# Transformer layer with stick-breaking attention, retention, convolutional FFN and paged decoding

A Trainium2 kernel in Tile, and a series of changes to it. Each change is traced through the code, then its result is given.

Python generators trace the input projections, paged decoding, retention, attention and the feed-forward blocks, and `_weave` interleaves them by their share of work done. TensorE multiplies split high and low F32R parts into PSUM tiles of 2 KiB per partition; ScalarE and VectorE evacuate them, and with Pool scale and normalise; DMAs move weights, pages and scratch tensors. In `attention` each pass of the loop runs `turn`, `av`, `qk` and then a waiting `post`, which normalises one pair of heads through `sb_norm`. Buffers are tagged tiles in pools with a fixed number of slots, and a tile holds its slot from its first write to its last reader. The recorded accesses of tiles order the engines, and the written order of first writes decides which tile of a tag takes a slot next.

## The inputs

The reference program's inputs, by name, type and shape:

~~~text
x_prompt: float32 [1, 2048, 1024]
x_sample: float32 [8, 8, 1024]
cache_k_pages: float32 [1, 160, 128, 8, 64]
cache_v_pages: float32 [1, 160, 128, 8, 64]
page_table: int32 [8, 16]
state_ret: float32 [1, 8, 4, 128, 128]
state_conv: float32 [1, 8, 2, 2816]
c_prompt: float32 [1, 1024]
c_sample: float32 [8, 1024]
w_ada: float32 [1, 1024, 6144]
b_ada: float32 [1, 6144]
norm_mix: float32 [1, 1024]
w_in: float32 [1, 1024, 3584]
ret_gn: float32 [1, 512]
sb_gn: float32 [1, 512]
sb_bias: float32 [1, 8]
w_out: float32 [1, 1024, 1024]
norm_ffn: float32 [1, 1024]
w_up_gate: float32 [1, 1024, 2816]
w_up_val: float32 [1, 1024, 2816]
conv_w: float32 [1, 3, 2816]
conv_b: float32 [1, 2816]
w_down: float32 [1, 2816, 1024]
norm_final: float32 [1024]
~~~

## The kernel

This version passes the check below. Parts that the changes do not touch are left out, as marked.

~~~python
import numpy as np
import concourse.bass as bass
from concourse import mybir
F32 = mybir.dt.float32
F32R = mybir.dt.float32r
I32 = mybir.dt.int32
AF = mybir.ActivationFunctionType
ALU = mybir.AluOpType
PSUM = bass.MemoryType.PSUM
DRAM = bass.MemoryType.DRAM
P = 128
D = 1024
KT = D // P
SEQ = 2048
NB = 4
TB = SEQ // NB
NT = TB // P
DB = 8
DS = 8
NS = DB * DS
HR = 4
HS = 8
DH = 64
IN_W = 3584
DFF = 2816
FT = DFF // P
PAST = 2048
PAGE = 128
NPG = PAST // PAGE
NPHYS = 160
EPS = 1e-6
SCALE = 0.125
RQ, RK, RV, RG, SQ, SK, SV = 0, 512, 1024, 1536, 2048, 2560, 3072
PARTS = [(0, 6), (6, 12), (12, 18), (18, 22)]
def _consts():
# ... lines 36 to 38 left out
    pos = np.concatenate([np.arange(SEQ), np.tile(PAST + np.arange(DS), DB)]).astype(f4)
# ... lines 40 to 46 left out
    def decays(c):
        idx = np.arange(c)
        diff = (idx[None, :] - idx[:, None]).astype(np.float64)
        qd = np.exp((idx + 1)[None, :] * lg[:, None])
        kd = np.exp((c - 1 - idx)[None, :] * lg[:, None])
        pre = np.where(diff[None] >= 0, np.exp(-(idx + 1)[None, :, None] * lg[:, None, None]), 0.0)
        return pre * dks, qd, kd * dks, np.exp(c * lg)
    decp, qdp, kdp, cdp = decays(P)
    decs, qds, kds, cds = decays(DS)
    ident = np.eye(P)
    dect = decp.transpose(1, 0, 2).reshape(P, HR * P)
    qdec = qdp.T
    kdec = kdp.T
    tok = np.arange(NS)
    same = (tok[:, None] // DS) == (tok[None, :] // DS)
    decT = np.zeros((P, HR, NS))
    for h in range(HR):
        decT[:NS, h] = np.where(same, decs[h][tok[:, None] % DS, tok[None, :] % DS], 0.0)
    qdecs = np.zeros((P, HR))
    qdecs[:NS] = qds[:, tok % DS].T
    kdecs = np.zeros((P, HR))
    kdecs[:NS] = kds[:, tok % DS].T
    rowmask = np.zeros((P, DB))
    rowmask[:NS] = (tok[:, None] // DS) == np.arange(DB)[None, :]
    r = np.arange(P)
    rh, rq = (r % 64) // DS, r % DS
    hm8 = (rh[:, None] == np.arange(HS)[None, :]).astype(np.float64)
    m8 = (np.arange(DS)[None, :] < rq[:, None]).astype(np.float64)
    gsum = (rq[:, None] == np.arange(DS)[None, :]).astype(np.float64)
    selb = np.zeros((P, P))
    selb[:HS] = np.arange(HS)[:, None] == rh[None, :]
    bo = np.kron(np.eye(2), np.ones((DH, DH))) / DH
    fold = np.zeros((P, 9))
    for i in range(9):
        fold[i, i] = fold[9 + i, i] = fold[18, i] = 1
    selp = np.zeros((P, P))
    selp[0] = selp[9] = selp[18] = 1
    sels = np.zeros((P, NS))
    for t in range(NS):
        sels[1 + t // DS, t] = sels[10 + t // DS, t] = sels[18, t] = 1
    parts = dict(
        ident=ident, selb=selb, bo=bo, fold=fold, selp=selp, sels=sels,
        hm8=hm8, m8=m8, gsum=gsum, kdec=kdec, kdecs=kdecs, qdec=qdec, qdecs=qdecs, rowmask=rowmask,
        dect=dect, decs=decT.reshape(P, HR * NS),
    )
    off, cols, where = 0, [], {}
    for n, a in parts.items():
        where[n] = (off, a.shape[1])
        cols.append(a)
        off += a.shape[1]
    return rot, np.ascontiguousarray(np.concatenate(cols, 1).astype(f4)), where, [
        [float(v) for v in c] for c in (cdp, cds)
    ]
ROT, CON, WHERE, CDS = _consts()
C_SMALL = WHERE["dect"][0]
class _Stream:
    def __init__(self, gen, total):
        self.gen, self.total, self.got, self.live = gen, float(total), 0.0, True
    def step(self):
        try:
            got = next(self.gen)
        except StopIteration:
            self.live = False
            return True
        if got is None:
            return False
        self.got += got
        return True
def _weave(streams, until=None):
    while any(s.live for s in streams) and (until is None or until.live):
        for s in sorted((s for s in streams if s.live), key=lambda s: s.got / s.total):
            if s.step():
                break
        else:
            raise RuntimeError("streams wait for each other")
def body(tc, I, O):
# ... lines 123 to 126 left out
    def T(pl, shape, dt, tag):
        count[0] += 1
        return pl.tile(shape, dt, tag=tag, name=f"{tag}_{count[0]}")
    def tt(eng, o, a, b, op):
        eng.tensor_tensor(o, a, b, op)
    def f(ap):
        return ap.bitcast(F32)
    def dma(eng, o, i):
        eng.dma_start(f(o) if o.dtype == F32R else o, f(i) if i.dtype == F32R else i)
    def ld(o, i):
        dma(sp, o, i)
    def sv(o, i):
        dma(sp, o, i)
    def split(hi, lo, src, eng=dve):
        act.copy(hi, src)
        tt(eng, lo, src, f(hi), ALU.subtract)
    w_in, w_out = I["w_in"][0], I["w_out"][0]
    w_ug, w_uv, w_dn = I["w_up_gate"][0], I["w_up_val"][0], I["w_down"][0]
# ... lines 145 to 148 left out
    dram_cm = tc.tile_pool(name="dram", bufs=1, space=DRAM)
# ... lines 150 to 170 left out
    cp_cm = tc.tile_pool(name="con", bufs=1)
# ... lines 172 to 174 left out
    c9_cm = tc.tile_pool(name="c9", bufs=1, side="right")
# ... lines 176 to 180 left out
    ld(con, I["con"][:, 0:C_SMALL])
    def cc(n, p=P):
        o, w = WHERE[n]
        return con[:p, o : o + w]
    def load_c(pl, n, p=P):
        o, w = WHERE[n]
        t = T(pl, [p, w], F32, "c_" + n)
        ld(t, I["con"][:p, o : o + w])
        return t
# ... lines 190 to 196 left out
    TILES = [(i, i * P, P) for i in range(NT)]
    V_NM, V_NF, V_CW, V_CB, V_SG = 0, 8, 16, 82, 104
    sm_cm = tc.tile_pool(name="small", bufs=3)
    wraw_cm = tc.tile_pool(name="wraw", bufs=2)
    whl_cm = tc.tile_pool(name="whl", bufs=6)
    wraw, whl, small = wraw_cm.__enter__(), whl_cm.__enter__(), sm_cm.__enter__()
    act_cm = tc.tile_pool(name="act", bufs=1)
    actp = act_cm.__enter__()
    acts = [T(actp, [P, 4, 2, TB + NS], F32R, f"act{i}") for i in range(2)]
    def psum_pools(nd, nz, na):
        cms = [
            tc.tile_pool(name="psd", bufs=nd, space=PSUM, reuse_waits="tile"),
            tc.tile_pool(name="psz", bufs=nz, space=PSUM, reuse_waits="tile"),
        ]
        if na:
            cms.append(tc.tile_pool(name="psa", bufs=na, space=PSUM))
        return cms, [c.__enter__() for c in cms]
    ps_cms, (psd, psz, psa) = psum_pools(4, 3, 1)
    def pd():
        return T(psd, [P, 512], F32, "d")
    def pz():
        return T(psz, [P, 512], F32, "z")
    def w_split(src, a, b, eng=dve):
        hi = T(whl, [P, a * b], F32R, "whl").rearrange("p (a b) -> p a b", a=a)
        lo = T(whl, [P, a * b], F32R, "whl").rearrange("p (a b) -> p a b", a=a)
        split(hi, lo, src, eng)
        return hi, lo
    def w_fm(src, c0):
        raw = T(wraw, [P, 2048], F32, "raw").rearrange("p (a b) -> p a b", a=8)
        ld(raw, src[:, c0 : c0 + 256].rearrange("(k p) c -> p k c", p=P))
        for m in range(2):
            yield w_split(raw[:, :, m * P : (m + 1) * P], 8, P)
    def w_rows(src, r0, n, c0, pl=None):
        for r in range(r0, r0 + n, 4):
            m = min(4, r0 + n - r)
            raw = T(pl or wraw, [P, 2048], F32, "raw").rearrange("p (a b) -> p a b", a=4)
            ld(
                raw[:, :m],
                src[r * P : (r + m) * P, c0 : c0 + 512].rearrange("(k p) c -> p k c", p=P),
            )
            yield r - r0, raw[:, :m]
    def w_tm(src, r0, n, c0):
        for r, raw in w_rows(src, r0, n, c0):
            for q in range(0, raw.shape[1], 2):
                yield r + q, w_split(raw[:, q : q + 2], 2, 512)
    def mm3(ps, s, m, start, stop):
        (sh, sl), (mh, ml) = s, m
        pe.matmul(ps, sh, mh, start=start, stop=False)
        pe.matmul(ps, sh, ml, start=False, stop=False)
        pe.matmul(ps, sl, mh, start=False, stop=stop)
    def tok_mm(ps, x, w, start, stop):
        if isinstance(x, tuple):
            mm3(ps, x, w, start, stop)
        else:
            pe.matmul(ps, x, w[0], start=start, stop=False)
            pe.matmul(ps, x, w[1], start=False, stop=stop)
    def fold(ps, n, pl):
        if n == P:
            return ps
        s = T(pl, [P, 512], F32, "hf")[:n]
        act.copy(s, ps[n : 2 * n])
        tt(dve, s, ps[:n], s, ALU.add)
        return s
    def side_by_side(x):
        return x.rearrange("p c n -> p (c n)")
    def act_rows(k, tile, smp):
        i, o, n = tile
        if i == NT:
            return side_by_side(smp[:, k])
        return acts[k // 4][:, k % 4, 0, o : o + n], acts[k // 4][:, k % 4, 1, o : o + n]
    def chunks(t):
        return [(0, 512)] if t == 512 else [(0, 288), (288, 576)]
    def fm_banks(t):
        return [(pd() if c0 == 0 else pz(), c0, c1) for c0, c1 in chunks(t)]
    def fm_chunk(wt, acts, ps, c0, c1, ks=range(KT)):
        for k in ks:
            a = acts[k // 4][:, k % 4]
            mm3(ps, (wt[0][:, k, :], wt[1][:, k, :]), (a[:, 0, c0:c1], a[:, 1, c0:c1]), k == 0, k == KT - 1)
    def dense_fm(wt, acts, t):
        out = fm_banks(t)
        for k in range(KT):
            a = acts[k // 4][:, k % 4]
            for ps, c0, c1 in out:
                mm3(
                    ps[:, : c1 - c0], (wt[0][:, k, :], wt[1][:, k, :]), (a[:, 0, c0:c1], a[:, 1, c0:c1]),
                    k == 0, k == KT - 1,
                )
        return out
    def by_tile(tiles, k0, n):
        order = [(k, tile) for k in range(k0, k0 + 2) for tile in tiles]
        return sorted(order, key=lambda kt: kt[1]) if k0 == n - 2 else order
# ... lines 288 to 300 left out
    def fm_tiles(src, c0, acts, t, wts):
        if wts:
            yield from enumerate(dense_pair(wts, acts, t, t != 512))
        else:
            for m, wt in enumerate(w_fm(src, c0)):
                yield m, dense_fm(wt, acts, t)
    def rstd_of(ss, n, scale, p=P):
        t = T(small, [P, 8], F32, "rs_a")
        r = T(small, [P, 8], F32, "rs_b")
        pool.tensor_scalar(t[:p, :n], ss, scale, EPS, ALU.mult, ALU.add)
        tt(pool, r[:p, :n], t[:p, :n], nhalf[:p, :n], ALU.pow)
        return r
    def row_rstd(x, junks, p=P):
        ss = T(small, [P, 2], F32, "ss")
        for c, junk in enumerate(junks):
            act.activation(junk[:p, :512], x[:p, c * 512 : (c + 1) * 512], AF.Square, accum_out=ss[:p, c : c + 1])
        return rows_rstd(ss, p)
    def rows_rstd(ss, p=P):
        t = T(small, [P, 1], F32, "sst")
        tt(pool, t[:p], ss[:p, 0:1], ss[:p, 1:2], ALU.add)
        return rstd_of(t[:p], 1, 1.0 / D, p)
    def row_norm(x, out, junk, p=P):
        r = row_rstd(x, [junk[:, :512], junk[:, 512:]], p)
        act.activation(out[:p, :], x[:p, :], AF.Copy, scale=r[:p, 0:1])
    def half_features(x, o, n, kh, A, B, acts, hpool):
        ks = slice(kh * 4, kh * 4 + 4)
        ps = pz()
        for k in range(4):
            pe.transpose(
                ps[:, k * n : (k + 1) * n], x[:n, k * P : (k + 1) * P], ident[:n, :n]
            )
        h = T(hpool, [P, 512], F32, "hf")
        if n == P and kh == 0:
            v = lambda a: a[:, : 4 * n].rearrange("p (k t) -> p k t", k=4)
            cf = lambda a: a[:, ks, 0:1].to_broadcast([P, 4, n])
            tt(dve, v(h), v(ps), cf(A), ALU.mult)
            tt(dve, v(h), v(h), cf(B), ALU.add)
        elif n == P:
            for k in range(4):
                c = slice(k * P, (k + 1) * P)
                act.activation(
                    h[:, c], ps[:, c], AF.Identity, bias=B[:, 4 + k, 0:1], scale=A[:, 4 + k, 0:1]
                )
        else:
            for k in range(4):
                v = lambda a: a[:, k * n : (k + 1) * n].rearrange("p (b t) -> p b t", b=DB)
                cf = lambda a: a[:, kh * 4 + k, 1:9].unsqueeze(2).to_broadcast([P, DB, DS])
                tt(dve, v(h), v(ps), cf(A), ALU.mult)
                tt(dve, v(h), v(h), cf(B), ALU.add)
        hi, lo = acts[:, :, 0, o : o + n], acts[:, :, 1, o : o + n]
        src = h[:, : 4 * n].rearrange("p (k t) -> p k t", k=4)
        act.copy(hi, src)
        tt(pool if n == P and kh else dve, lo, src, f(hi), ALU.subtract)
    def to_features(xs, o, n, A, B, acts, hpool):
        for kh in range(2):
            half_features(xs[kh], o, n, kh, A, B, acts[kh], hpool)
    def sb_norm(o, n, pl, gain, tag):
        m = T(pl, [P, n], F32, tag)
        act.activation(m, o, AF.Square)
        yield
        pb = pz()
        pe.matmul(pb[:, :n], cc("bo"), m, start=True, stop=True)
        dve.tensor_scalar(m, pb[:, :n], EPS, None, ALU.add)
        tt(pool, m, m, nhalf[:, 0:1].to_broadcast([P, n]), ALU.pow)
        yield
        yield
        dve.scalar_tensor_tensor(m, o, gain, m, ALU.mult, ALU.mult)
        return m
    def prep(pl, kp):
        sg = T(pl, [P, D], F32, "hj")[:9]
        act.activation(sg, c9, AF.Sigmoid)
        tt(dve, c9, c9, sg, ALU.mult)
        ps = pz()
        for k in range(KT):
            pe.transpose(ps[:, k * 16 : k * 16 + 9], c9[:, k * P : (k + 1) * P], ident[:9, :9])
        s18 = T(kp, [P, KT, 18], F32R, "s18")
        split(s18[:, :, 0:9], s18[:, :, 9:18], ps[:, : KT * 16].rearrange("p (k s) -> p k s", s=16)[:, :, 0:9])
        return s18
    def vectors(pl):
        rows = T(pl, [108, P], F32, "vrows")
        for nme, o, n in (
            ("norm_mix", V_NM, 8), ("norm_ffn", V_NF, 8), ("conv_w", V_CW, 66),
            ("conv_b", V_CB, 22), ("sb_gn", V_SG, 4),
        ):
            src = I[nme][0]
            if nme == "conv_w":
# ... lines 387 to 390 left out
        ps = pz()
        pe.transpose(ps[:, :108], rows, ident[:108, :108])
        dve.tensor_copy(vecs, ps[:, :108])
    def state_rows(pl):
        ps = pz()
        for half in range(2):
            r = T(pl, [P, 2048], F32, "raw")[:16, : DFF // 2]
            ld(r, I["state_conv"][0].rearrange("b j d -> (b j) d")[:, half * (DFF // 2) : (half + 1) * (DFF // 2)])
            for q in range(FT // 2):
                i = half * (FT // 2) + q
                pe.transpose(ps[:, i * 16 : (i + 1) * 16], r[:, q * P : (q + 1) * P], ident[:16, :16])
        dve.tensor_copy(
            scarry, ps[:, : FT * 16].rearrange("p (i b j) -> p i b j", i=FT, b=DB)
        )
    def ada(pl, s18, js, first=None):
        for j in js:
            ar = T(pl, [P, 512], F32, "ar")[:19]
            if first is not None:
                ps = pd()
                for k0, raw in first.pop(j, None) or w_rows(I["w_ada"][0], 0, KT, j * 512, pl):
                    for q in range(0, 4, 2):
                        w = w_split(raw[:, q : q + 2], 2, 512)
# ... lines 413 to 465 left out
            yield 0.9
    def raw_features(hp, xT):
        for i, o, n in TILES + [(NT, TB, NS)]:
            x = T(hp, [P, D], F32, "hx")
# ... lines 470 to 495 left out
    def in_rows(g, ip, i):
        x = T(ip, [P, D], F32, "vst" if i == 2 else "xt")
        ld(x, xp[g * TB + i * P : g * TB + (i + 1) * P, :])
        r = row_rstd(x, [T(ip, [P, 512], F32, "hf") for _ in range(2)])
        act.activation(x, x, AF.Copy, scale=r[:, 0:1])
        return x[:, :512], x[:, 512:]
    def in_block(g, ip, smp):
# ... lines 503 to 513 left out
        def put(dst, dst_s, st):
            sv(dst.rearrange("c p t -> p c t"), st[:, :, :TB])
            if samp:
                sv(dst_s.rearrange("c p t -> p c t"), st[:, :, TB:])
# ... lines 518 to 577 left out
        def fin_rv(i, n, ps):
            s = T(ip, [P, 512], F32, "hf")
            act.copy(s[:n], ps[:n])
            sv(rv_sc[g][i] if i < NT else rvs_sc, s[:n])
        def fin_rg(i, n, ps):
            s = T(ip, [P, 512], F32, "hf")
            act.activation(s[:n], ps[:n], AF.Sigmoid)
            tt(dve, s[:n], ps[:n], s[:n], ALU.mult)
            tt(pool, s[:n], s[:n], gnm[0][:n], ALU.mult)
            sv(rg_sc[g][i] if i < NT else rgs_sc, s[:n])
        def ret_qk():
            for j2 in range(2):
                for col, sc, ss in ((RQ, rq_sc, rqs_sc), (RK, rk_sc, rks_sc)):
                    for m, outs in fm_tiles(w_in, col + j2 * 256, acts, t, first_in.pop((g, j2, col), None)):
                        h = 2 * j2 + m
                        o = T(ip, [P, t], F32, "kf")
                        for ps, c0, c1 in outs:
                            n = c1 - c0
                            sw = T(ip, [P, 512], F32, "hf")
                            act.copy(sw[0:64, :n], ps[64:128, :n])
                            act.copy(sw[64:128, :n], ps[0:64, :n])
                            tt(dve, o[:, c0:c1], ps[:, :n], rt[:, 0, c0:c1], ALU.mult)
                            tt(pool, sw[:, :n], sw[:, :n], rt[:, 1, c0:c1], ALU.mult)
                            tt(dve, o[:, c0:c1], o[:, c0:c1], sw[:, :n], ALU.add)
                        sv(sc[g][h], o[:, :TB])
                        if samp:
                            sv(ss[h], o[:, TB:])
                        yield cost / 2
        def next_weights():
            col = RQ if g + 1 == NB - 1 else SQ
            first_in[g + 1, 0, col] = list(w_fm(w_in, col))
        def look_ahead():
            if g + 1 < NB:
                for i in range(3):
                    ahead[(g + 1, i)] = in_rows(g + 1, ip, i)
        def stick():
            yield from sb_qk()
            if g == NB - 1:
                look_ahead()
            yield from token_major(SV, fin_v)
            done.add(("in", g))
        def retn():
            yield from ret_qk()
            yield from token_major(RV, fin_rv)
            if g < NB - 1:
                look_ahead()
            yield from token_major(RG, fin_rg, next_weights if g < NB - 1 else None)
            done.add(("ret", g))
        if g == NB - 1:
            yield from retn()
            yield from stick()
        else:
            yield from stick()
            yield from retn()
    def decode(dp):
        pt32 = T(dp, [1, DB * NPG], I32, "ptab")
        ld(pt32, I["page_table"].rearrange("(o b) n -> o (b n)", o=1))
        sbc = T(dp, [HS, 1], F32, "sbc")
        ld(sbc, I["sb_bias"].rearrange("o h -> h o"))
        ps = pz()
        pe.matmul(ps[:, 0:1], cc("selb", HS), sbc, start=True, stop=True)
        bias = T(dp, [P, 2], F32, "dbias")
        dve.tensor_scalar(bias[:, 0:1], ps[:, 0:1], 1.0, None, ALU.mult)
        dve.tensor_scalar(bias[:, 1:2], ps[:, 0:1], -1.0, None, ALU.mult)
        m8 = cc("m8")
        m8n = T(dp, [P, DS], F32, "m8n")
        dve.tensor_scalar(m8n, m8, -1.0, 1.0, ALU.mult, ALU.add)
        while ("in", 0) not in done:
            yield None
        yield 69.0
        qsm = T(dp, [P, 4, 2, NS], F32R, "qsm")
        ksm = T(dp, [P, 4, 2, NS], F32R, "ksm")
        for j in range(4):
            ld(qsm[:, j], qs_sc[j].rearrange("c p t -> p c t"))
            ld(ksm[:, j], ks_sc[j].rearrange("c p t -> p c t"))
        oT = T(dp, [P, 4, NS], F32, "oT")
        loads = []
        def page(src, b, n, tag):
            i = b * NPG + n
            if len(loads) < 8:
                r = sp.value_load(pt32[0:1, i : i + 1], min_val=0, max_val=NPHYS - 1)
            else:
                with tc.issue_after(loads[-8].ins):
                    r = sp.value_load(pt32[0:1, i : i + 1], min_val=0, max_val=NPHYS - 1)
            t = T(dp, [P, 512], F32, tag)
            loads.append(sp.dma_start(t, src[bass.ds(r, 1)].rearrange("a p d -> (a p) d")))
            return t
        qbd, z2, aT, aTn, khls, cys, vhs, accs = {}, {}, {}, {}, {}, {}, {}, {}
        def k_load(pr, sg, bi):
            b = 2 * pr + bi
            if sg == 7:
                q = T(dp, [P, 672], F32R, "qbd")
                pool.memset(f(q), 0.0)
                for a in range(2):
# ... lines 672 to 678 left out
                qbd[b] = q
            khl = khls[bi] = T(dp, [P, 2, 4, 264], F32R, "khl")
            if sg == 7:
                for c in range(2):
                    pool.tensor_copy(khl[:, c, :, 256:264], f(ksm[:, :, c, b * DS : (b + 1) * DS]))
            for p in range(2):
                kr = page(pages_k, b, 2 * sg + p, "page")
                ps = pz()
                for j in range(4):
                    pe.transpose(ps[:, j * P : (j + 1) * P], kr[:, j * P : (j + 1) * P], ident)
                pv = ps.rearrange("p (j t) -> p j t", j=4)
                split(khl[:, 0, :, p * P : (p + 1) * P], khl[:, 1, :, p * P : (p + 1) * P], pv)
        def k_z(pr, sg, bi):
# ... lines 692 to 713 left out
            if first:
                tt(pool, be[:, 256:264], be[:, 256:264], m8, ALU.mult)
                tt(dve, om[:, 256:264], om[:, 256:264], m8n, ALU.max)
                pool.memset(om[:, n : n + 1], 1.0)
                init = 1.0
            else:
                pool.tensor_copy(om[:, n : n + 1], cys[pr])
                init = cys[pr]
            rv = om[:, 0:n][:, ::-1]
            dve.tensor_tensor_scan(rv, rv, rv, init, ALU.mult, ALU.bypass)
            cys[pr] = T(dp, [P, 1], F32, "dcy")
            pool.tensor_copy(cys[pr], om[:, 0:1])
            tt(dve, be[:, :n], be[:, :n], om[:, 1 : n + 1], ALU.mult)
            aT[pr, sg] = be
        def k_at(pr, sg):
            be = aT[pr, sg]
            t = aT[pr, sg] = T(dp, [P, 2, 2, P], F32R, "aT")
            ps = pz()
            for p in range(2):
                pe.transpose(ps[:, p * P : (p + 1) * P], be[:, p * P : (p + 1) * P], ident)
            pv = ps[:, :256].rearrange("p (g b r) -> p g b r", g=2, b=2)
            split(t[:, :, :, 0:64], t[:, :, :, 64:128], pv)
            if sg == 7:
                n = aTn[pr] = T(dp, [DS, 2, P], F32R, "aTn")
                ps = pz()
                pe.transpose(ps[:DS, :P], be[:, 256:264], ident)
                pv = ps[:DS, :P].rearrange("p (b r) -> p b r", b=2)
                split(n[:, :, 0:64], n[:, :, 64:128], pv)
        def v_load(pr, bi, n):
            b = 2 * pr + bi
            vh = vhs[pr, bi, n] = T(dp, [P, 2, 512], F32R, "vhl")
            if n == NPG:
                ld(vh[:DS], vs_sc[:, b * DS : (b + 1) * DS, :].rearrange("c p d -> p c d"))
            else:
                split(vh[:, 0], vh[:, 1], page(pages_v, b, n, "page"))
        def v_mm(pr, bi, n):
            b, vh = 2 * pr + bi, vhs.pop((pr, bi, n))
            if n == NPG:
                accs[b] = T(psa, [P, 512], F32, "acc")
                st, k = aTn[pr][:, bi, :], DS
            else:
                st, k = aT[pr, n // 2][:, n % 2, bi, :], P
            for c in range(2):
                pe.matmul(accs[b], st, vh[:k, c, :], start=(n == NPG and c == 0), stop=(n == 0 and c == 1))
            if n == 0:
                tm = vhs[b] = T(dp, [P, 512], F32, "tm")
                heads = lambda x: x.rearrange("p (h d) -> p h d", h=HS)
                tt(dve, heads(tm), heads(accs[b]), cc("hm8").unsqueeze(2).to_broadcast([P, HS, DH]), ALU.mult)
        def v_out(b):
            tm = vhs.pop(b)
            ps = pz()
            for j in range(4):
                pe.matmul(ps[:, j * DS : (j + 1) * DS], tm[:, j * P : (j + 1) * P], cc("gsum"), start=True, stop=True)
            dve.tensor_copy(oT[:, :, b * DS : (b + 1) * DS], ps[:, : 4 * DS].rearrange("p (j t) -> p j t", j=4))
        ks = [(pr, sg, bi) for pr in range(DB // 2) for sg in range(7, -1, -1) for bi in range(2)]
        vs = [(pr, bi, n) for pr in range(DB // 2) for bi in range(2) for n in range(NPG, -1, -1)]
        ready, nv = 0, 0
        def v_step():
            if nv >= 2 and vs[nv - 2][2] == 0:
                v_out(2 * vs[nv - 2][0] + vs[nv - 2][1])
            if 1 <= nv <= len(vs):
                v_mm(*vs[nv - 1])
            if nv < len(vs):
                v_load(*vs[nv])
        for t in range(len(ks) + 4):
            if t >= 4 and t % 2 == 1 or t == len(ks) + 3:
                u = (t - 4) // 2
                if u < len(ks) // 2:
                    k_at(*ks[2 * u][:2])
                    if u % 8 == 7:
                        ready = u // 8 + 1
# ... lines 785 to 798 left out
        for j in range(4):
            m = yield from steps(sb_norm(oT[:, j, :], NS, dp, vecs[:, V_SG + j : V_SG + j + 1], "dm"), 0.2)
            mh = T(dp, [P, 2, NS], F32R, "dmh")
            split(mh[:, 0], mh[:, 1], m)
            sv(mixs_sc[4 + j], mh)
        done.add("decode")
    def group_norm(ps, gg, qd, pl, n):
        mv = T(pl, [P, HR, 2], F32, "mv")
        for h in range(HR):
            st = T(pl, [P, 6], F32, "bst")
            dve.bn_stats(st[:n], ps[:n, h * P : (h + 1) * P])
            dve.bn_aggr(mv[:n, h, :], st[:n])
        va = T(pl, [P, HR], F32, "va")
        tt(pool, va[:n], mv[:n, :, 1], qd, ALU.mult)
        tt(pool, va[:n], va[:n], qd, ALU.mult)
        r = rstd_of(va[:n], HR, 1.0, n)
        tt(pool, r[:n, :HR], r[:n, :HR], qd, ALU.mult)
        nm = T(pl, [P, HR], F32, "nm")
# ... lines 817 to 825 left out
        return on
    def ret_out(on, n, pl, dst):
        pt = pz()
        for h in range(HR):
            pe.transpose(pt[:, h * n : (h + 1) * n], on[:n, h * P : (h + 1) * P], ident[:n, :n])
        pv = pt[:, : HR * n].rearrange("p (h t) -> p h t", h=HR)
        for h2 in range(0, HR, 2):
            mh = T(pl, [P, 2, 2, n], F32R, "rmh")
            split(mh[:, :, 0, :], mh[:, :, 1, :], pv[:, h2 : h2 + 2])
            for h in range(2):
                sv(dst(h2 + h), mh[:, h])
    def retention(rp):
        dect = load_c(rp, "dect")
        S = [None]
# ... lines 840 to 886 left out
        def third(c):
            g, i = divmod(c, NT)
            ret_out(st.pop(c), P, rp, lambda h: mix_sc[g][h][:, :, i * P : (i + 1) * P])
            if i == NT - 1:
                done.add(("rdone", g))
# ... lines 892 to 905 left out
    def retention_sample(rp):
# ... lines 907 to 914 left out
        for h in range(HR):
# ... lines 916 to 920 left out
            S = [T(rp, [P, 4, P], F32, "rmh") for _ in range(2)]
# ... lines 922 to 954 left out
    def attention(blocks, tp):
        units = [(g, j, a, s) for g in blocks for j in range(4) for a in range(2) for s in range(g, -1, -1)]
        qs, kv, As, hl, accs, cys, o2s, posts = {}, {}, {}, {}, {}, {}, {}, []
        def qk(u, i):
# ... lines 959 to 988 left out
            else:
                pool.tensor_copy(om[:, n : n + 1], cys[i])
                init = cys[i]
            rv = om[:, 0:n][:, ::-1]
            dve.tensor_tensor_scan(rv, rv, rv, init, ALU.mult, ALU.bypass)
            if s > 0:
                cys[i] = T(tp, [P, 1], F32, f"acy{i}")
                pool.tensor_copy(cys[i], om[:, 0:1])
            tt(dve, be[:, :n], be[:, :n], om[:, 1 : n + 1], ALU.mult)
            As[u, i] = be
        def turn(u, kt):
            g, j, a, s = units[u]
            i0 = kt if s == g else 0
            ps = pz()
            for i in range(i0, NT):
                pe.transpose(ps[:, i * P : (i + 1) * P], As[u, i][:, kt * P : (kt + 1) * P], ident)
            cs = slice(i0 * P, 512)
            ah, al = T(tp, [P, 512], F32R, "ahl"), T(tp, [P, 512], F32R, "ahl")
            split(ah[:, cs], al[:, cs], ps[:, cs])
            hl[u, kt] = ah, al
        def av(u, kt):
            g, j, a, s = units[u]
            cs = slice(kt * P if s == g else 0, 512)
            if s == g and kt == 0:
                accs[0] = T(psa, [P, 512], F32, "acc")
            for c, m in enumerate(hl.pop((u, kt))):
                pe.matmul(
                    accs[0][:, cs], kv[u][1][:, kt, :], m[:, cs],
                    start=(s == g and kt == 0 and c == 0), stop=(s == 0 and kt == NT - 1 and c == 1),
                )
            if s == 0 and kt == NT - 1:
                if a == 0:
                    o2s[0] = T(tp, [P, 512], F32, "o2")
                lo = T(tp, [P, 512], F32, "sbsq")[:64]
                act.copy(lo, accs[0][64:128, :])
                tt(dve, o2s[0][a * DH : (a + 1) * DH, :], accs[0][0:64, :], lo, ALU.add)
                if a == 1:
                    posts.append(post(g, j, o2s[0]))
        def post(g, j, o2):
            m = yield from sb_norm(o2, 512, tp, vecs[:, V_SG + j : V_SG + j + 1], "sbsq")
            mh = [T(tp, [P, 512], F32R, "ahl") for _ in range(2)]
            split(mh[0], mh[1], m)
            for c in range(2):
                sv(mix_sc[g][4 + j][:, c, :], mh[c])
            if j == 3:
                done.add(("attn", g))
        total = 4 * len(units)
        t = 0
        while t < total + 6 or posts:
            if 5 <= t < total + 5:
                turn(*divmod(t - 5, 4))
            if 6 <= t < total + 6:
                av(*divmod(t - 6, 4))
            if t < total:
                while ("in", units[t // 4][0]) not in done:
                    yield None
                qk(*divmod(t, 4))
            if posts:
# ... lines 1047 to 1052 left out
    def out_block(g, xpools, fp, samp):
# ... lines 1054 to 1066 left out
        for i, o, n in tiles:
            x = T(xpool, [P, 1024], F32, "ff")
            ld(x[:n], xp[g * TB + o : g * TB + o + n, :] if i < NT else xs)
            x2.append(x)
            ss.append(T(small, [P, 2], F32, f"os{i}"))
        xn = []
        for half in range(2):
            pss = [pd() if i < NT else pz() for i, _, _ in tiles]
            for k0, (hi, lo) in w_tm(w_out, 0, KT, half * 512):
                for k, tile in by_tile(tiles, k0, KT):
                    tok_mm(
                        pss[tile[0]], act_rows(k, tile, smp), (hi[:, k - k0, :], lo[:, k - k0, :]),
# ... lines 1079 to 1098 left out
    def load_g(i, half, fp, spool):
        cs = slice(half * 512, half * 512 + 512)
        gm = T(fp, [P, 512], F32, "gp")
        ld(gm, gp_sc[i][:, cs])
        gs = None
        if spool:
            gs = T(spool, [P, 512], F32, "gs")[:NS]
            ld(gs, gs_sc[i][:, cs])
        return gm, gs
    def residual(ps, gate, x2, half, n, fp, eng):
        cs = slice(half * 512, half * 512 + 512)
        tmp = T(fp, [P, 512], F32, "hf")
        tt(dve, tmp[:n], fold(ps, n, fp)[:n], gate[:n, :], ALU.mult)
        tt(eng, x2[:n, cs], x2[:n, cs], tmp[:n], ALU.add)
    def ffn_block(g, x2, fp, samp, after=None):
# ... lines 1114 to 1146 left out
        for f0, f1 in PARTS:
            ffs = {}
            last = f1 == FT
            for fa in range(f0, f1, 2):
# ... lines 1151 to 1162 left out
                for m, wt in enumerate(w_fm(w_uv, fa * P)):
# ... lines 1164 to 1175 left out
                    yield cost / 2
            def one(pss, tile, fi, w, q):
                i, o, n = tile
                x, xs = ffs[fi]
                tok_mm(
                    pss[i], side_by_side(xs) if i == NT else (x[:, 0, o : o + n], x[:, 1, o : o + n]),
                    (w[0][:, q, :], w[1][:, q, :]), fi == f0, fi == f1 - 1,
                )
            if samp and last:
                conv_state(FT - 2, fp)
            def finish(i, o, n, nf, eng):
                y = T(fp, [P, 2 * t], F32, "ff")
                act.activation(y[:n, :512], x2[i][:n, 512:], AF.Square, accum_out=ss[i][:n, 1:2])
                tt(eng, y[:n, 512:D], x2[i][:n, 512:], nf[:n], ALU.mult)
                yield
                r = rows_rstd(ss[i], n)
                act.activation(y[:n, :512], x2[i][:n, :512], AF.Copy, scale=r[:n, 0:1])
                dve.tensor_scalar(y[:n, 512:D], y[:n, 512:D], r[:n, 0:1], None, ALU.mult)
                sv(O["y_prompt"][g * TB + o : g * TB + o + n, :] if i < NT else O["y_sample"], y[:n, :D])
            for half in range(2):
# ... lines 1196 to 1217 left out
                else:
# ... lines 1219 to 1222 left out
                    for i, o, n in tiles:
                        residual(pss[i], gfs[half][i == NT], x2[i], half, n, fp, dve if samp else pool)
                        if last:
                            ss[i] = T(small, [P, 2], F32, f"os{i}")
                            junk = T(fp, [P, 512], F32, "hf")
                            act.activation(junk[:n], x2[i][:n, :512], AF.Square, accum_out=ss[i][:n, 0:1])
                            tt(pool, x2[i][:n, :512], x2[i][:n, :512], nf[:n], ALU.mult)
        yield 1.0
        return got
    def conv_state(fi, fp):
        s = T(fp, [P, 512], F32, "hf")
        ps = pz()
        for q in range(2):
            cs = T(fp, [P, 18], F32, "cvc")
            pool.tensor_copy(cs[:, 0:2], carry[:, fi + q, :])
            pool.tensor_copy(cs[:, 2:18], scarry[:, fi + q].rearrange("p b j -> p (b j)"))
            pe.transpose(ps[:18, q * P : (q + 1) * P], cs, ident)
        act.copy(s[:18, : 2 * P], ps[:18, : 2 * P])
        cs = slice(fi * P, (fi + 2) * P)
        sv(O["conv_state_prompt"][:, cs], s[0:2, : 2 * P])
        sv(O["conv_state_sample"].rearrange("b j d -> (b j) d")[:, cs], s[2:18, : 2 * P])
    def steps(gen, cost):
        while True:
            try:
                next(gen)
            except StopIteration as e:
                return e.value
            yield cost
    def chain(*gens):
        for g in gens:
            yield from g
    tile_pool = lambda name, bufs=1: tc.tile_pool(name=name, bufs=bufs, reuse_waits="tile")
    with tile_pool("in1", 2) as ip0:
        ip = _Bufs(ip0, dict(xt=2, rot=1, hf=3, st=2, kf=2, vst=1, ar=1, s18=1, gnm=1))
        with tile_pool("head", 2) as hp0:
            hp = _Bufs(hp0, dict(hx=3, hj=1, xT=1, vrows=1, raw=4, ar=2))
            first = {2: list(w_rows(I["w_ada"][0], 0, KT, 1024, hp))}
            s18 = prep(hp, ip)
            xT = T(hp, [P, KT, TB + NS], F32, "xT")
            feats = raw_features(hp, xT)
            vectors(hp)
            for n, _ in enumerate(ada(hp, s18, (2, 0, 3), first)):
                if n:
                    next(feats, None)
            for _ in ada(hp, s18, (1,), first):
                pass
            first_in[0, 0, SQ] = list(w_fm(w_in, SQ))
            modulate(xT, coef[0], coef[1], acts, range(4))
            modulate(xT, coef[0], coef[1], acts, range(4, 8))
            bb = T(cp, [P, HS], F32, "bb")
            ld(bb, I["sb_bias"][0].partition_broadcast(P))
            nb = T(cp, [P, HS], F32, "nb")
            dve.tensor_scalar(nb, bb, -1.0, None, ALU.mult)
            gnm.append(T(ip, [P, 512], F32, "gnm"))
            ld(gnm[0], I["ret_gn"][0].partition_broadcast(P))
            state_rows(hp)
        c9_cm.__exit__(None, None, None)
        with tile_pool("dec", 2) as dp0:
            dp = _Bufs(
                dp0,
                dict(smp=1, page=3, khl=2, vhl=3, aT=10, qsm=1, ksm=1, oT=1,
                     tm=1, sbsq=1, dm=1, dmh=1, ptab=1, sbc=1, dbias=1, m8n=1),
            )
            smp = T(dp, [P, KT, 2, NS], F32R, "smp")
            for kh in range(2):
                pool.tensor_copy(smp[:, kh * 4 : kh * 4 + 4], f(acts[kh][:, :, :, TB:]))
            ins = _Stream(
                chain(*[in_block(g, ip, smp) for g in range(NB)]), 650.0
            )
            rest = _Stream(ada(ip, s18, (4, 5, 6, 7, 8, 9, 10, 11)), 60.0)
            side = _Stream(decode(dp), 490.0)
            _weave([ins, side, rest], side)
        with tile_pool("ret", 1) as rp0, tile_pool("att0", 2) as tp0:
            rp = _Bufs(rp0, dict(rmh=3, qT=2, kT=1, rv=2, rg=2, scd=2, km=1, on=3, S=2, bst=4, mv=2, nm=2, va=2))
            tp = _Bufs(tp0, dict(aq=1, abe=6, aom=2, ahl=4, o2=1, sbsq=1))
            ins.total, ins.got = 650.0 - ins.got, 0.0
            _weave([
                ins,
                rest,
                _Stream(chain(retention_sample(rp), retention(rp)), 100.0),
                _Stream(attention([0], tp), 60),
            ])
    right = lambda name, bufs=1: tc.tile_pool(name=name, bufs=bufs, side="right", reuse_waits="tile")
    att_cm, x3_cm = right("att", 2), right("x3")
    tp = _Bufs(att_cm.__enter__(), dict(abe=8, aom=2, ahl=6, o2=1, sbsq=1))
    with tile_pool("mlp") as fp0:
        fp = _Bufs(fp0, dict(ff=12, hf=3, a=2, c=3, gp=4))
        side_pool = []
        def last_pool():
            att_cm.__exit__(None, None, None)
            side_pool.append(_Bufs(x3_cm.__enter__(), dict(ff=5, gs=2, smp=1, a=2, c=4, hf=4)))
            return side_pool[0]
        state = []
        def mlps():
            st = yield from out_block(0, lambda: fp, fp, False)
            for g in range(3):
                nxt = out_block(g + 1, last_pool if g == 2 else lambda: fp, fp, g == 2)
                st = yield from ffn_block(g, st, fp, False, nxt)
            state.append(st)
        _weave([_Stream(mlps(), 1230.0), _Stream(attention([1, 2, 3], tp), 420)])
    with tile_pool("mlp3") as fp0:
        fp = _Two(side_pool[0], ("a", "c", "hf"), _Bufs(fp0, dict(ff=9, gp=4, gs=2, cvc=4)))
        for _ in ffn_block(3, state[0], fp, True):
            pass
    for c in (x3_cm, *reversed(ps_cms)):
# ... lines 1328 to 1330 left out
class _Bufs:
    def __init__(self, pool, bufs):
        self.pool, self.bufs = pool, bufs
    def tile(self, shape, dt, tag, name):
        if tag in self.bufs:
            return self.pool.tile(shape, dt, tag=tag, name=name, bufs=self.bufs[tag])
        return self.pool.tile(shape, dt, tag=tag, name=name)
class _Two:
    def __init__(self, first, tags, second):
        self.first, self.tags, self.second = first, tags, second
    def tile(self, shape, dt, tag, name):
        return (self.first if tag in self.tags else self.second).tile(shape, dt, tag=tag, name=name)
_INS = [
# ... lines 1344 to 1347 left out
_OUTS = [
# ... lines 1349 to 1359 left out
def kernel(**inputs):
# ... lines 1361 to 1368 left out
    for key, a in arrays.items():
        ins[key[3:]] = nc.dram_tensor(key, a.shape, mybir.dt.from_np(a.dtype), kind="ExternalInput").ap()
    for name, shape, _ in _OUTS:
        outs[name] = nc.dram_tensor(f"out_{name}", shape, F32, kind="ExternalOutput").ap()
# ... lines 1373 to 1377 left out
~~~

## The check

Each version is built for the chip and then run in the instruction-level simulator with its race detector on. The run must end, and the outputs must be finite and agree with the reference within bounds. A version can fail by a data race (a PSUM bank conflict among them), a semaphore race, a deadlock, NaN or inf, wrong values, a read of memory that it has not written, or a refusal by the build. The simulator fills memory that was never written with NaN and refuses most reads of bytes that still belong to an earlier tile. Tile gives a tile its slot at its first write; tiles of one tag take their slots in the order in which the code first writes them, while other ready work may be reordered; a deadlock over slots is found when the kernel is built.

## Change 1, to the kernel above

~~~diff
--- before.py
+++ after.py
@@ -75,7 +75,12 @@
     gsum = (rq[:, None] == np.arange(DS)[None, :]).astype(np.float64)
     selb = np.zeros((P, P))
     selb[:HS] = np.arange(HS)[:, None] == rh[None, :]
-    bo = np.kron(np.eye(2), np.ones((DH, DH))) / DH
+    bo2 = np.zeros((P, 2))
+    bo2[:64, 0] = 1
+    bo2[64:, 1] = 1
+    sel4 = np.zeros((P, P))
+    sel4[0, :64] = sel4[2, :64] = 1
+    sel4[1, 64:] = sel4[3, 64:] = 1
     fold = np.zeros((P, 9))
     for i in range(9):
         fold[i, i] = fold[9 + i, i] = fold[18, i] = 1
@@ -85,7 +90,7 @@
     for t in range(NS):
         sels[1 + t // DS, t] = sels[10 + t // DS, t] = sels[18, t] = 1
     parts = dict(
-        ident=ident, selb=selb, bo=bo, fold=fold, selp=selp, sels=sels,
+        ident=ident, selb=selb, bo2=bo2, sel4=sel4, fold=fold, selp=selp, sels=sels,
         hm8=hm8, m8=m8, gsum=gsum, kdec=kdec, kdecs=kdecs, qdec=qdec, qdecs=qdecs, rowmask=rowmask,
         dect=dect, decs=decT.reshape(P, HR * NS),
     )
@@ -354,18 +359,38 @@
     def to_features(xs, o, n, A, B, acts, hpool):
         for kh in range(2):
             half_features(xs[kh], o, n, kh, A, B, acts[kh], hpool)
-    def sb_norm(o, n, pl, gain, tag):
-        m = T(pl, [P, n], F32, tag)
-        act.activation(m, o, AF.Square)
+    def sb_norm(o, n, pl, gain, tag, rtag="sbsq", wait=0):
+        w = min(P, n)
+        nt = n // w
+        sq = T(pl, [P, n], F32, "sbsq")
+        act.activation(sq, o, AF.Square)
+        yield
+        pm = pz()
+        for t in range(nt):
+            pe.matmul(pm[:w, 2 * t : 2 * t + 2], sq[:, t * w : (t + 1) * w], cc("bo2"), start=True, stop=True)
+        ms = T(small, [P, 8], F32, "sbms")
+        dve.tensor_copy(ms[:w, : 2 * nt], pm[:w, : 2 * nt])
+        r = rstd_of(ms[:w, : 2 * nt], 2 * nt, 1.0 / DH, w)
+        r4 = T(small, [P, 4, 4], F32, "sbr4")
+        rh = T(small, [P, 8], F32R, "sbrh")
+        rv = r[:w, : 2 * nt].rearrange("p (t a) -> p t a", a=2)
+        rhv = rh[:w, : 2 * nt].rearrange("p (t a) -> p t a", a=2)
+        pool.tensor_copy(rhv, rv)
+        pool.tensor_copy(r4[:w, :nt, 0:2], f(rhv))
+        tt(pool, r4[:w, :nt, 2:4], rv, f(rhv), ALU.subtract)
+        for _ in range(1 + wait):
+            yield
+        pt = pz()
+        for t in range(nt):
+            pe.transpose(pt[:4, t * w : (t + 1) * w], r4[:w, t, :], ident[:w, :w])
+        rt = T(pl, [P, n], F32R, rtag)[:4]
+        act.copy(rt, pt[:4, :n])
         yield
         pb = pz()
-        pe.matmul(pb[:, :n], cc("bo"), m, start=True, stop=True)
-        dve.tensor_scalar(m, pb[:, :n], EPS, None, ALU.add)
-        tt(pool, m, m, nhalf[:, 0:1].to_broadcast([P, n]), ALU.pow)
-        yield
-        yield
-        dve.scalar_tensor_tensor(m, o, gain, m, ALU.mult, ALU.mult)
-        return m
+        pe.matmul(pb[:, :n], sel4, rt, start=True, stop=True)
+        out = T(pl, [P, n], F32, tag)
+        dve.scalar_tensor_tensor(out, o, gain, pb[:, :n], ALU.mult, ALU.mult)
+        return out
     def prep(pl, kp):
         sg = T(pl, [P, D], F32, "hj")[:9]
         act.activation(sg, c9, AF.Sigmoid)
@@ -1025,7 +1050,7 @@
                 if a == 1:
                     posts.append(post(g, j, o2s[0]))
         def post(g, j, o2):
-            m = yield from sb_norm(o2, 512, tp, vecs[:, V_SG + j : V_SG + j + 1], "sbsq")
+            m = yield from sb_norm(o2, 512, tp, vecs[:, V_SG + j : V_SG + j + 1], "sbsq", *(("ahl", 1) if g else ()))
             mh = [T(tp, [P, 512], F32R, "ahl") for _ in range(2)]
             split(mh[0], mh[1], m)
             for c in range(2):
@@ -1273,6 +1298,8 @@
             ld(bb, I["sb_bias"][0].partition_broadcast(P))
             nb = T(cp, [P, HS], F32, "nb")
             dve.tensor_scalar(nb, bb, -1.0, None, ALU.mult)
+            sel4 = T(cp, [4, P], F32R, "sel4")
+            dve.tensor_copy(sel4, cc("sel4", 4))
             gnm.append(T(ip, [P, 512], F32, "gnm"))
             ld(gnm[0], I["ret_gn"][0].partition_broadcast(P))
             state_rows(hp)
~~~

The change rewrites `sb_norm` to sum squares per token with `bo2`, take the root on a small tile, transpose its high and low parts, and spread them through `sel4`. Two things are to be checked: whether `sq`, `rt`, `out` and the `lo` of `av` can take the `sbsq` slots in written order without a circular wait, and whether the `sel4` product restores each head's factor on the right partitions and columns.

In block 0 `av` finishes pair j at pass T = 8j+13 and appends its post; `if posts:` stands after `av` and gives a post one segment per pass. Three yields put `sq` at T, `rt` at T+2 and `out` at T+3; the next `lo` is written at T+4. In `sbsq` the `o2` add reads `lo`, the `bo2` matmuls at T+1 read `sq`, the `sel4` matmul reads `rt` and `split` reads `out`, each before the next tile's first write. In blocks 1 to 3 `rt` uses `ahl`, `out` falls at T+4 and the next `lo` at T+8 or beyond. Every wait points to an earlier line, so no circle forms.

`r4[:w, t, :]` holds two heads' high parts in columns 0 and 1, their low parts in 2 and 3. Transposed, these are the four rows of `rt`, with tokens along columns. `sel4` joins rows 0 and 2 on partitions 0 to 63 and rows 1 and 3 on 64 to 127, the halves that `bo2` sums.

Verdict: it passes the check.

Result: the version passed the check.

## Change 2, on top of change 1

~~~diff
--- before.py
+++ after.py
@@ -359,7 +359,7 @@
     def to_features(xs, o, n, A, B, acts, hpool):
         for kh in range(2):
             half_features(xs[kh], o, n, kh, A, B, acts[kh], hpool)
-    def sb_norm(o, n, pl, gain, tag, rtag="sbsq", wait=0):
+    def sb_norm(o, n, pl, gain, tag):
         w = min(P, n)
         nt = n // w
         sq = T(pl, [P, n], F32, "sbsq")
@@ -378,12 +378,11 @@
         pool.tensor_copy(rhv, rv)
         pool.tensor_copy(r4[:w, :nt, 0:2], f(rhv))
         tt(pool, r4[:w, :nt, 2:4], rv, f(rhv), ALU.subtract)
-        for _ in range(1 + wait):
-            yield
+        yield
         pt = pz()
         for t in range(nt):
             pe.transpose(pt[:4, t * w : (t + 1) * w], r4[:w, t, :], ident[:w, :w])
-        rt = T(pl, [P, n], F32R, rtag)[:4]
+        rt = T(pl, [P, n], F32R, "sbsq")[:4]
         act.copy(rt, pt[:4, :n])
         yield
         pb = pz()
@@ -1050,7 +1049,7 @@
                 if a == 1:
                     posts.append(post(g, j, o2s[0]))
         def post(g, j, o2):
-            m = yield from sb_norm(o2, 512, tp, vecs[:, V_SG + j : V_SG + j + 1], "sbsq", *(("ahl", 1) if g else ()))
+            m = yield from sb_norm(o2, 512, tp, vecs[:, V_SG + j : V_SG + j + 1], "sbsq")
             mh = [T(tp, [P, 512], F32R, "ahl") for _ in range(2)]
             split(mh[0], mh[1], m)
             for c in range(2):
~~~

The change drops the `rtag` and `wait` arguments of `sb_norm`, so `rt` always uses the tag `sbsq` and one step precedes the transposes. Two things are to be checked: whether the last reader of `sq` is traced independently of `rt`, which takes the same single slot, and whether `out` is first written before the next head's `lo` asks for `sbsq` in every block.

`sq` is read only by the `bo2` matmuls, four of them for 512 columns. They need `sq`, a constant and a `z` slot, and nothing of `rt`. Their output passes through `ms`, `r`, `r4` and the transposes to `act.copy(rt, pt[:4, :n])`, the first write of `rt`. All readers of `sq` are therefore predecessors of that write, and the one `sbsq` slot is free for it. The `sel4` matmul then reads `rt` before `out` is written. In `decode` the same pair shares one slot, and `out` goes to `dm`.

A post is appended in `av` at pass T, and `if posts:` below it gives one segment per pass. Three yields place `sq` at T, the matmuls at T+1, `rt` at T+2 and `out` with its `split` at T+3. A head takes 4(g+1) passes, so the next `lo` is written at T+4, T+8, T+12 or T+16. `out` precedes it in all four blocks, and `o2` is read before its next tile needs the slot.

Verdict: it passes the check.

Result: the version passed the check.

## Change 3, on top of change 1

~~~diff
--- before.py
+++ after.py
@@ -378,8 +378,7 @@
         pool.tensor_copy(rhv, rv)
         pool.tensor_copy(r4[:w, :nt, 0:2], f(rhv))
         tt(pool, r4[:w, :nt, 2:4], rv, f(rhv), ALU.subtract)
-        for _ in range(1 + wait):
-            yield
+        yield
         pt = pz()
         for t in range(nt):
             pe.transpose(pt[:4, t * w : (t + 1) * w], r4[:w, t, :], ident[:w, :w])
~~~

The change replaces the variable number of yields before the transposes in `sb_norm` with a single yield, leaving `wait` unused. Two things are to be checked: whether `rt`, written one step earlier in later blocks, fits among the `ahl` tiles of `turn` and `av` without a circular wait, and whether the transposes still wait for the Pool writes of `r4` without the extra step.

In blocks 1 to 3 the pool gives `ahl` six slots. At pass T+2 `turn` writes a pair, `av` reads the pair before it, and the post writes `rt`: three tiles live. At T+3 `turn` adds a pair, making five. `av` then reads the older pair, the `sel4` matmul reads `rt`, and `split` writes two `mh` tiles, making four. The pair of T+4 brings the count to six even while the `mh` stores run. Every release comes from a line above the write that needs the slot, so no circle forms.

Block 0 keeps `rt` in `sbsq` and its three yields: `out` is written at T+3, the next `lo` at T+4.

The transposes read `r4[:w, t, :]`, which `pool.tensor_copy` and the Pool subtraction write. A yield only changes the order in which generators are traced. The wait of TensorE on Pool is derived from the recorded write and read of the same tile, so it exists with one yield as with two.

Verdict: it passes the check.

Result: the version passed the check.

## Change 4, on top of change 1

~~~diff
--- before.py
+++ after.py
@@ -388,9 +388,8 @@
         yield
         pb = pz()
         pe.matmul(pb[:, :n], sel4, rt, start=True, stop=True)
-        out = T(pl, [P, n], F32, tag)
-        dve.scalar_tensor_tensor(out, o, gain, pb[:, :n], ALU.mult, ALU.mult)
-        return out
+        dve.scalar_tensor_tensor(sq, o, gain, pb[:, :n], ALU.mult, ALU.mult)
+        return sq
     def prep(pl, kp):
         sg = T(pl, [P, D], F32, "hj")[:9]
         act.activation(sg, c9, AF.Sigmoid)
~~~

The change makes `sb_norm` write its result into `sq` and return that tile, in place of allocating `out`. Two things are to be checked: whether `rt` can obtain its slot where it shares the tag `sbsq` with a `sq` that now lives until the function's end, and whether the final write to `sq` is ordered after the `bo2` matmuls that read the squares.

`decode` calls `sb_norm` with the default `rtag`, so `rt` has the tag `sbsq`, and the pool `dec` is given `sbsq=1`. `sq` takes that slot at `act.activation(sq, o, AF.Square)`. Its last accesses are now `dve.scalar_tensor_tensor(sq, o, gain, pb[:, :n], ALU.mult, ALU.mult)` and the caller's `split`.

`act.copy(rt, pt[:4, :n])` waits for the slot of `sq`. The release of `sq` waits for the final product. That product reads `pb`, which the `sel4` matmul writes from `rt`, and `rt` cannot be written. One slot serves two tiles that must be live together, so the circle closes at the first head pair of `decode`. Block 0 of `attention` repeats it with `sbsq=1` in `att0`, but `decode` is woven in earlier and meets it first. Blocks 1 to 3 put `rt` in `ahl`.

The final write to `sq` is in order: it depends on `pb`, and through `rt`, `r4`, `ms` and `pm` on every `bo2` matmul that read the squares.

Verdict: it deadlocks.

Result: the version deadlocked.

~~~text
DeadlockException: Deadlock detected!
Tile xt_2054_11552 (needed by I-11553, InstDMACopy from kernel.py::140) is waiting for a slot of tag 'xt' of pool 'in1' (bufs=2); all of that tag's slots are held by xt_1949_11128, xt_1956_11142.
Tile sbsq_1862_10827 (needed by I-10828, InstTensorCopy from kernel.py::387) is waiting for a slot of tag 'sbsq' of pool 'dec' (bufs=1); all of that tag's slots are held by sbsq_1854_10810.
Tile whl_2135_11934 (needed by I-11936, InstTensorCopy from kernel.py::146) is waiting for a slot of tag 'whl' of pool 'whl' (bufs=6); all of that tag's slots are held by whl_2033_11456, whl_2034_11457, whl_2035_11460, whl_2036_11461, whl_2122_11868, whl_2123_11869.
[cut]
~~~

## Change 5, on top of change 2

~~~diff
--- before.py
+++ after.py
@@ -362,7 +362,8 @@
     def sb_norm(o, n, pl, gain, tag):
         w = min(P, n)
         nt = n // w
-        sq = T(pl, [P, n], F32, "sbsq")
+        tile = T(pl, [P, n], F32R, tag)
+        sq = f(tile)
         act.activation(sq, o, AF.Square)
         yield
         pm = pz()
@@ -379,10 +380,11 @@
         pool.tensor_copy(r4[:w, :nt, 0:2], f(rhv))
         tt(pool, r4[:w, :nt, 2:4], rv, f(rhv), ALU.subtract)
         yield
+        yield
         pt = pz()
         for t in range(nt):
             pe.transpose(pt[:4, t * w : (t + 1) * w], r4[:w, t, :], ident[:w, :w])
-        rt = T(pl, [P, n], F32R, "sbsq")[:4]
+        rt = tile[:4]
         act.copy(rt, pt[:4, :n])
         yield
         pb = pz()
~~~

The change keeps the squares and `rt` of `sb_norm` in one F32R tile of the caller's tag and adds a yield before the transposes. Two things are to be checked: whether the copy into `tile[:4]` waits for the `bo2` matmuls that read the squares, and whether `out`, the next head's `lo` and the `o2` tiles can take their single slots without a circular wait.

The `bo2` matmuls read `sq`, a view of `tile`, and write `pm`. `ms`, `r`, `r4` and the transposes follow from `pm`, and `act.copy(rt, pt[:4, :n])` reads the transposes. The copy into `tile[:4]` thus depends on every matmul that read the squares, and the `sel4` matmul reads only those four partitions. This order holds.

In block 0 a post now has four yields: `tile` is first written at pass T, `rt` at T+3, `out` at T+4. The next pair's a = 0 head ends 4 passes after T, and `av` runs above `if posts:`. So in `sbsq`, with one slot in `att0`, the order of first writes is `tile`, `lo`, `out`.

The `sel4` matmul frees `tile`, and `lo` takes the slot. `lo` is freed by the add into the new `o2`, which waits for the single `o2` slot. The old `o2` keeps it until `out` has read it as `o`. `out` waits for the slot of `lo`, and the circle is closed.

Verdict: it deadlocks.

Result: the version deadlocked.

~~~text
DeadlockException: Deadlock detected!
Tile aq_2399_13029 (needed by I-13030, InstDMACopy from kernel.py::140) is waiting for a slot of tag 'aq' of pool 'att0' (bufs=1); all of that tag's slots are held by aq_2300_12630.
Tile akk_2500_13469 (needed by I-13470, InstDMACopy from kernel.py::140) is waiting for a slot of tag 'akk' of pool 'att0' (bufs=2); all of that tag's slots are held by akk_2301_12633, akk_2400_13032.
Tile acc_2349_12821 (needed by I-12822, InstMatmult from kernel.py::1041) is waiting for a slot of tag 'acc' of pool 'psa' (bufs=1); all of that tag's slots are held by acc_2248_12418.
Tile avv_2401_13035 (needed by I-13036, InstDMACopy from kernel.py::140) is waiting for a slot of tag 'avv' of pool 'att0' (bufs=2); all of that tag's slots are held by avv_2198_12202, avv_2302_12636.
[cut]
~~~

## Change 6, on top of change 1

~~~diff
--- before.py
+++ after.py
@@ -90,9 +90,9 @@
     for t in range(NS):
         sels[1 + t // DS, t] = sels[10 + t // DS, t] = sels[18, t] = 1
     parts = dict(
-        ident=ident, selb=selb, bo2=bo2, sel4=sel4, fold=fold, selp=selp, sels=sels,
-        hm8=hm8, m8=m8, gsum=gsum, kdec=kdec, kdecs=kdecs, qdec=qdec, qdecs=qdecs, rowmask=rowmask,
-        dect=dect, decs=decT.reshape(P, HR * NS),
+        ident=ident, bo2=bo2, fold=fold, selp=selp, sels=sels,
+        kdec=kdec, kdecs=kdecs, qdec=qdec, qdecs=qdecs, rowmask=rowmask,
+        hm8=hm8, m8=m8, gsum=gsum, selb=selb, sel4=sel4, dect=dect, decs=decT.reshape(P, HR * NS),
     )
     off, cols, where = 0, [], {}
     for n, a in parts.items():
@@ -103,7 +103,7 @@
         [float(v) for v in c] for c in (cdp, cds)
     ]
 ROT, CON, WHERE, CDS = _consts()
-C_SMALL = WHERE["dect"][0]
+C_SMALL = WHERE["hm8"][0]
 class _Stream:
     def __init__(self, gen, total):
         self.gen, self.total, self.got, self.live = gen, float(total), 0.0, True
@@ -359,7 +359,7 @@
     def to_features(xs, o, n, A, B, acts, hpool):
         for kh in range(2):
             half_features(xs[kh], o, n, kh, A, B, acts[kh], hpool)
-    def sb_norm(o, n, pl, gain, tag, rtag="sbsq", wait=0):
+    def sb_norm(o, n, pl, gain, tag, wait=0, rtag="sbrt"):
         w = min(P, n)
         nt = n // w
         sq = T(pl, [P, n], F32, "sbsq")
@@ -660,11 +660,11 @@
         sbc = T(dp, [HS, 1], F32, "sbc")
         ld(sbc, I["sb_bias"].rearrange("o h -> h o"))
         ps = pz()
-        pe.matmul(ps[:, 0:1], cc("selb", HS), sbc, start=True, stop=True)
+        selb, hm8, m8, gsum = [load_c(dp, n, p) for n, p in (("selb", HS), ("hm8", P), ("m8", P), ("gsum", P))]
+        pe.matmul(ps[:, 0:1], selb, sbc, start=True, stop=True)
         bias = T(dp, [P, 2], F32, "dbias")
         dve.tensor_scalar(bias[:, 0:1], ps[:, 0:1], 1.0, None, ALU.mult)
         dve.tensor_scalar(bias[:, 1:2], ps[:, 0:1], -1.0, None, ALU.mult)
-        m8 = cc("m8")
         m8n = T(dp, [P, DS], F32, "m8n")
         dve.tensor_scalar(m8n, m8, -1.0, 1.0, ALU.mult, ALU.add)
         while ("in", 0) not in done:
@@ -783,12 +783,12 @@
             if n == 0:
                 tm = vhs[b] = T(dp, [P, 512], F32, "tm")
                 heads = lambda x: x.rearrange("p (h d) -> p h d", h=HS)
-                tt(dve, heads(tm), heads(accs[b]), cc("hm8").unsqueeze(2).to_broadcast([P, HS, DH]), ALU.mult)
+                tt(dve, heads(tm), heads(accs[b]), hm8.unsqueeze(2).to_broadcast([P, HS, DH]), ALU.mult)
         def v_out(b):
             tm = vhs.pop(b)
             ps = pz()
             for j in range(4):
-                pe.matmul(ps[:, j * DS : (j + 1) * DS], tm[:, j * P : (j + 1) * P], cc("gsum"), start=True, stop=True)
+                pe.matmul(ps[:, j * DS : (j + 1) * DS], tm[:, j * P : (j + 1) * P], gsum, start=True, stop=True)
             dve.tensor_copy(oT[:, :, b * DS : (b + 1) * DS], ps[:, : 4 * DS].rearrange("p (j t) -> p j t", j=4))
         ks = [(pr, sg, bi) for pr in range(DB // 2) for sg in range(7, -1, -1) for bi in range(2)]
         vs = [(pr, bi, n) for pr in range(DB // 2) for bi in range(2) for n in range(NPG, -1, -1)]
@@ -1050,7 +1050,7 @@
                 if a == 1:
                     posts.append(post(g, j, o2s[0]))
         def post(g, j, o2):
-            m = yield from sb_norm(o2, 512, tp, vecs[:, V_SG + j : V_SG + j + 1], "sbsq", *(("ahl", 1) if g else ()))
+            m = yield from sb_norm(o2, 512, tp, vecs[:, V_SG + j : V_SG + j + 1], "sbsq", 1, "ahl" if g else "sbrt")
             mh = [T(tp, [P, 512], F32R, "ahl") for _ in range(2)]
             split(mh[0], mh[1], m)
             for c in range(2):
@@ -1299,7 +1299,7 @@
             nb = T(cp, [P, HS], F32, "nb")
             dve.tensor_scalar(nb, bb, -1.0, None, ALU.mult)
             sel4 = T(cp, [4, P], F32R, "sel4")
-            dve.tensor_copy(sel4, cc("sel4", 4))
+            dve.tensor_copy(sel4, load_c(hp, "sel4", 4))
             gnm.append(T(ip, [P, 512], F32, "gnm"))
             ld(gnm[0], I["ret_gn"][0].partition_broadcast(P))
             state_rows(hp)
@@ -1308,7 +1308,7 @@
             dp = _Bufs(
                 dp0,
                 dict(smp=1, page=3, khl=2, vhl=3, aT=10, qsm=1, ksm=1, oT=1,
-                     tm=1, sbsq=1, dm=1, dmh=1, ptab=1, sbc=1, dbias=1, m8n=1),
+                     tm=1, sbsq=1, sbrt=1, dm=1, dmh=1, ptab=1, sbc=1, dbias=1, m8n=1),
             )
             smp = T(dp, [P, KT, 2, NS], F32R, "smp")
             for kh in range(2):
@@ -1321,7 +1321,7 @@
             _weave([ins, side, rest], side)
         with tile_pool("ret", 1) as rp0, tile_pool("att0", 2) as tp0:
             rp = _Bufs(rp0, dict(rmh=3, qT=2, kT=1, rv=2, rg=2, scd=2, km=1, on=3, S=2, bst=4, mv=2, nm=2, va=2))
-            tp = _Bufs(tp0, dict(aq=1, abe=6, aom=2, ahl=4, o2=1, sbsq=1))
+            tp = _Bufs(tp0, dict(aq=1, abe=6, aom=2, ahl=4, o2=1, sbsq=1, sbrt=1))
             ins.total, ins.got = 650.0 - ins.got, 0.0
             _weave([
                 ins,
~~~

The change loads `hm8`, `m8`, `gsum`, `selb` and `sel4` separately rather than with `con`, gives `rt` a tag `sbrt`, and makes `post` pass a wait of 1 for every block. Two things are to be checked: whether every remaining `cc` read lies within the shortened `C_SMALL` load, and whether `out` and the next head's `lo` take `sbsq` in an order compatible with releasing `o2`.

`parts` now runs from `ident` to `rowmask` in 128 + 2 + 9 + 128 + 64 + 16 + 8 = 355 columns, and `C_SMALL` ends there. `bo2` lies inside. The printed uses of `selb`, `hm8`, `m8`, `gsum` and `sel4` read tiles from `load_c`, which loads each from its own offset in `I["con"]`. This place holds.

`post` passes a wait of 1 in block 0 too, so `range(1 + wait)` yields twice and a post has five segments: `sq` at pass T, the `bo2` matmuls at T+1, `rt` at T+3, `out` at T+4. `rt` is in `sbrt`, so `sbsq` is free once those matmuls have read `sq`. At T+4 `av`, above `if posts:`, writes the next `lo` into that one slot before `out` is traced.

`lo` is released by the add into the next `o2`. That `o2` waits for the single slot of the old one, which is released when `out` reads it. `out` waits for `sbsq`, held by `lo`. All three wait on each other.

Verdict: it deadlocks.

Result: the version deadlocked.

~~~text
DeadlockException: Deadlock detected!
Tile aq_2409_13044 (needed by I-13045, InstDMACopy from kernel.py::140) is waiting for a slot of tag 'aq' of pool 'att0' (bufs=1); all of that tag's slots are held by aq_2309_12644.
Tile akk_2510_13484 (needed by I-13485, InstDMACopy from kernel.py::140) is waiting for a slot of tag 'akk' of pool 'att0' (bufs=2); all of that tag's slots are held by akk_2310_12647, akk_2410_13047.
Tile acc_2359_12836 (needed by I-12837, InstMatmult from kernel.py::1040) is waiting for a slot of tag 'acc' of pool 'psa' (bufs=1); all of that tag's slots are held by acc_2257_12432.
Tile avv_2411_13050 (needed by I-13051, InstDMACopy from kernel.py::140) is waiting for a slot of tag 'avv' of pool 'att0' (bufs=2); all of that tag's slots are held by avv_2207_12216, avv_2311_12650.
[cut]
~~~
